# A change to a kernel

A Trainium2 kernel in raw Bass. Each change is traced through the code before it is run; then its result is given, and at the end why.

## The inputs

From the reference program:

~~~python
D_MODEL = 1024
BATCH = 1
SEQ = 512
DEPTH = 2
DEC_BATCH = 8
DEC_SEQ = 4
PAST_LEN = 4096
PAGE_SIZE = 128
MIX_WIDTH = D_MODEL
HEAD_DIM = 64
A_HEADS = 4
A_WIDTH = A_HEADS * HEAD_DIM
A_CHUNK = 128
B_GROUPS = 4
B_WIDTH = MIX_WIDTH // 4
CONV_W = 3
C_HEADS = 8
C_WIDTH = C_HEADS * HEAD_DIM
RET_CHUNK = 128
ROPE_BASE = 10000.0
D_FF = -(-8 * D_MODEL // (3 * 256)) * 256
IN_COLS = 2 * A_WIDTH + 3 * B_WIDTH + 4 * C_WIDTH
EPS = 1e-6
kernel_name = 'hybrid_gmlp_shortconv_retention_step'
_drawn_inputs = setup_inputs
def setup_inputs(seed: int = 0) -> dict:
    key = jax.random.key(seed)
    ks = jax.random.split(key, 24)
    nrm = jax.random.normal
    f32 = jnp.float32
    return {
        'x_prompt': nrm(ks[0], (BATCH, SEQ, D_MODEL), f32),
        'x_sample': nrm(ks[1], (DEC_BATCH, DEC_SEQ, D_MODEL), f32),
        'state_ret': nrm(ks[2], (DEPTH, DEC_BATCH, C_HEADS, HEAD_DIM, HEAD_DIM), f32),
        'state_conv': nrm(ks[3], (DEPTH, DEC_BATCH, CONV_W - 1, B_WIDTH), f32),
        'w_in': nrm(ks[4], (DEPTH, D_MODEL, IN_COLS), f32) * D_MODEL ** -0.5,
        'w_out': nrm(ks[5], (DEPTH, MIX_WIDTH, D_MODEL), f32) * MIX_WIDTH ** -0.5,
        'w_s': nrm(ks[6], (DEPTH, A_HEADS, A_CHUNK, A_CHUNK), f32) * A_CHUNK ** -0.5,
        'b_s': 1.0 + 0.1 * nrm(ks[7], (DEPTH, A_HEADS, A_CHUNK), f32),
        'ln_g': 1.0 + 0.05 * nrm(ks[8], (DEPTH, A_WIDTH), f32),
        'ln_b': 0.02 * nrm(ks[9], (DEPTH, A_WIDTH), f32),
        'conv_w': nrm(ks[10], (DEPTH, CONV_W, B_WIDTH), f32) * CONV_W ** -0.5,
        'g_pre_mix': 1.0 + 0.05 * nrm(ks[11], (DEPTH, D_MODEL), f32),
        'g_post_mix': 1.0 + 0.05 * nrm(ks[12], (DEPTH, D_MODEL), f32),
        'g_pre_ffn': 1.0 + 0.05 * nrm(ks[13], (DEPTH, D_MODEL), f32),
        'g_post_ffn': 1.0 + 0.05 * nrm(ks[14], (DEPTH, D_MODEL), f32),
        'w_gate': nrm(ks[15], (DEPTH, D_MODEL, D_FF), f32) * D_MODEL ** -0.5,
        'w_up': nrm(ks[16], (DEPTH, D_MODEL, D_FF), f32) * D_MODEL ** -0.5,
        'w_down': nrm(ks[17], (DEPTH, D_FF, D_MODEL), f32) * D_FF ** -0.5,
    }
def setup_inputs(seed=0):
    import zlib
    import numpy as np
    out = dict(_drawn_inputs(seed))
    spreads = {}
    factors = {'ln_b': 2.877}
    for name, (base, spread) in spreads.items():
        noise = np.random.default_rng([zlib.crc32(name.encode()), seed]).standard_normal(out[name].shape)
        drawn = base * np.exp(spread * noise) if base else spread * noise
        out[name] = __import__('jax').numpy.asarray(drawn.astype(out[name].dtype))
    for name, factor in factors.items():
        out[name] = (out[name] * factor).astype(out[name].dtype)
    return out
~~~

## The kernel

This version passes the check below. Parts that the changes do not touch are left out, as marked.

~~~python
from contextlib import ExitStack
import numpy as np
import concourse.bass as bass
from concourse import mybir
F32 = mybir.dt.float32
F32R = mybir.dt.float32r
ACT = mybir.ActivationFunctionType
ALU = mybir.AluOpType
P = 128
DEPTH, D, FF = 2, 1024, 2816
SEQ, DB, DS = 512, 8, 4
NS = DB * DS
T = SEQ + NS
H2 = T // 2
CH = 128
NC = SEQ // CH
HEADS, HD, AHEADS = 8, 64, 4
HP = HEADS // 2
# ... lines 19 to 23 left out
K01, K23, V01, V23, Q01, Q23, AV, AU, BB, BC, BX, G01, G23 = range(13)
WIN_COLUMNS = [7, 8, 9, 10, 5, 6, 1, 0, 2, 3, 4, 11, 12]
N_WIN = 2 * len(WIN_COLUMNS)
N_WOUT = 8
N_FFN = 4 * (FF // 256)
DOWN_K = [4, 4, 4, 4, 4, 2]
N_DOWN = 4 * len(DOWN_K)
OUT0, FFN0, DOWN0 = N_WIN, N_WIN + N_WOUT, N_WIN + N_WOUT + N_FFN
UNITS = DOWN0 + N_DOWN
# ... lines 33 to 38 stand in the diff
N_CONST = 576
T_DM, T_DMS, T_COS, T_SIN, T_QD, T_TRIL, T_TRILS = 0, 1024, 1280, 1824, 2368, 3008, 3136
N_TAB = 3168
def tables():
# ... lines 43 to 49 left out
    for hp in range(HP):
# ... lines 51 to 58 left out
    for hp in range(2):
# ... lines 60 to 67 left out
    same = (js[None] // DS == js[:, None] // DS) & (ds_ >= 0)
# ... lines 69 to 75 stand in the diff
    t[:, T_COS:T_COS + T] = np.cos(ang)
    t[:, T_SIN:T_SIN + T] = np.sin(ang) * sign
    qi = np.concatenate([j, js % DS]) + 1.0
    for hp in range(HP):
# ... lines 80 to 85 left out
class Signal:
    def __init__(self, sem, per_layer):
# ... lines 88 to 94 stand in the diff
        self.n += 1
        return self.n
def build(nc, x_prompt, x_sample, state_ret, state_conv, w_in, w_out, w_s, b_s, ln_g, ln_b, conv_w,
# ... lines 98 to 100 left out
    with ctx:
        at = [(nc.sbuf_base + 31) // 32 * 32]
        def sb(name, shape, dt=F32, where=None):
            size = 4 * int(np.prod(shape[1:]))
            if where is None:
                where = at[0]
                at[0] += (size + 31) // 32 * 32
            buf = nc.alloc_sbuf_tensor_at(name, shape, dt, offset=where)
            place[name] = where
            return buf
        place = {}
        cst = sb("cst", [P, N_CONST])
# ... lines 113 to 116 left out
        eps = sb("eps", [P, 1])
# ... lines 118 to 120 left out
        acc = sb("acc", [P, 2, T])
        E = [sb(f"evac{i}", [P, 2, T]) for i in range(2)]
# ... lines 123 to 132 left out
        at[0] = mix0
# ... lines 134 to 136 left out
        qo = sb("qo", [P, HP, T])
# ... lines 138 to 143 stand in the diff
        vexp = sb("vexp", [NS, 4, DB, HD], F32, place["probs"])
        sg = sb("sg", [P, HP, T])
# ... lines 146 to 148 left out
        a_u = sb("a_u", [P, 2, T])
# ... lines 150 to 160 left out
        ws_t = sb("ws_t", [P, AHEADS, CH])
# ... lines 162 to 170 left out
        at[0] = mix0
        xrow = sb("xrow", [P, NC + 1, D])
        ident = cst[:, C_ID:C_ID + P]
        ps = ctx.enter_context(nc.psum_tensor("ps", [P, 8, 512], F32))
        def sem(name):
            return ctx.enter_context(nc.semaphore(name))
        def signal(name, per=0):
            return Signal(sem(name), per)
# ... lines 179 to 189 left out
        tables_landed = signal("tables_landed", 16 * 13)
# ... lines 191 to 200 left out
        post_sq = signal("post_sq", 2 * 8)
# ... lines 202 to 207 left out
        win_done, win_out = signal("win_done", N_WIN // 2), signal("win_out", N_WIN)
        wide_done = signal("wide_done", 8)
        gate_done, gate_out = signal("gate_done", 11), signal("gate_out", 22)
# ... lines 211 to 223 stand in the diff
        z_made, z_last_made, z_rows_made = signal("z_made", 1), signal("z_last_made", 1), signal("z_rows_made", 1)
        b_made = signal("b_made", 1)
        ab_hi_made, ab_lo_made = signal("ab_hi_made", 2), signal("ab_lo_made", 2)
        values_spread, sample_state = signal("values_spread", 2), signal("sample_state", 4)
        silu_g = signal("silu_g", 2)
        c_made, c_hi_made, c_lo_made = signal("c_made", 2), signal("c_hi_made", 2), signal("c_lo_made", 2)
        y_stored = signal("y_stored")
        vec_own = Own(sem("vec_own"), VEC_OWN)
# ... lines 232 to 236 left out
        def alone(eng):
            eng.sem_inc(waits_carried, 1)
        def pair_done(eng, layer, half, done, n, pos, more=0):
# ... lines 240 to 243 left out
        def over(ap, shape):
            return ap.to_broadcast(shape)
        @block.sync
        def _(sp):
            def load(layer, pos, more, src, nk=4):
                s = pos % RING
                sp.wait_ge(w_used[s], USES[s] * layer + pos // RING + more + 1)
                alone(sp)
                sp.dma_start(w_raw[s][:, 0:nk, :], src).then_inc(w_landed[s], 16)
            def part(w, layer, k0, nk, c0):
                rows = w[bass.ds(layer, 1), P * k0:P * (k0 + nk), bass.ds(c0, 256)]
                return rows.rearrange("o (k p) c -> p (o k) c", p=P)
            with sp.Fori(0, DEPTH) as l:
# ... lines 257 to 265 stand in the diff
                            load(l, FFN0 + 2 * i + kh, j, part(w, l, 4 * kh, 4, j * 256))
# ... lines 267 to 270 left out
        def _(pool):
            pool.memset(ones[:], 1.0).then_inc(eps_set, 1)
            pool.memset(eps[:], EPS).then_inc(eps_set, 1)
            pool.dma_start(cst[:], const).then_inc(const_landed, 16)
# ... lines 275 to 319 left out
        def _(pe):
# ... lines 321 to 377 left out
            with pe.Fori(0, DEPTH) as l:
                task = [0]
                def task_done(ins):
                    ins.then_inc(mix_pe.sem, 1)
                    task[0] += 1
                def after(signal, n):
                    pe.wait_ge(signal.sem, signal.at(l, n))
                def setup_weights():
                    pe.wait_ge(tables_landed.sem, tables_landed.at(l, 16 * 13))
# ... lines 387 to 391 left out
                def setup_rows():
                    after(spatial_made, 1)
                    pe.wait_ge(r_pre_made.sem, r_pre_made.at(l, 2))
                    for hp in range(2):
                        pe.matmul(ps[:, 7, CH * hp:CH * hp + CH], cst[0:AHEADS, C_SEL + P * hp:C_SEL + P * hp + P],
# ... lines 397 to 408 stand in the diff
                        transpose(ps[:, bank, P * c:P * c + P], src[:, P * c:P * c + P], ident)
                    task_done(transpose(ps[0:NS, rows_bank, dst_c:dst_c + P], src[:, SEQ:T], ident))
                def turn_k(hp):
                    def free():
                        pe.wait_ge(roped.sem, roped.at(l, hp // 2 + 1))
                        after(*((k_tok_made, hp - 1) if hp >= 2 else (setup_read, 1)))
                    turn(kT[:, hp, :], 4 + hp % 2, P * hp, 6, free)
                def turn_v(hp):
                    def free():
                        pe.wait_ge(win_out.sem, win_out.at(l, 2 * (V01 + hp // 2) + 2))
                        if hp >= 2:
                            after(v_tok_made, hp - 1)
                        else:
                            after(k_tok_made, hp + 3)
                    turn(E[(V01 + hp // 2) % 2][:, hp % 2, :], 4 + hp % 2, P * hp, 7, free)
# ... lines 424 to 444 left out
                def attend(c):
# ... lines 446 to 449 left out
                    else:
# ... lines 451 to 456 stand in the diff
                        pe.matmul(out, v_tok[:, c, HD * h:HD * h + HD], probs[:, c % 2, by_parity(h), :],
# ... lines 458 to 460 left out
                    for h in range(HEADS):
                        rows = slice(HD * (h % 2), HD * (h % 2) + HD)
                        mm = pe.matmul(ps[rows, 7, HD * (h // 2):HD * (h // 2) + HD],
# ... lines 464 to 469 stand in the diff
                        mm = pe.matmul(ps[0:NS, 4 + h % 2, NS * (h // 2):NS * (h // 2) + NS], kT[rows, h // 2, SEQ:T],
                                       qo[rows, h // 2, SEQ:T], start=True, stop=True)
                    return mm
                def attend_s():
# ... lines 474 to 489 left out
                def state_s(r, banks):
                    after(values_spread, r + 1)
                    for i, hp in enumerate((2 * r, 2 * r + 1)):
                        for e in range(2):
                            h = 2 * hp + e
                            mm = pe.matmul(ps[HD * e:HD * e + HD, banks[i], 0:512],
                                           k_tok[0:NS, NC, HD * h:HD * h + HD],
                                           vexp[:, 2 * i + e].rearrange("p b e -> p (b e)"),
                                           start=True, stop=True)
                    task_done(mm)
# ... lines 500 to 518 left out
                def chunk_step(c):
                    def run():
                        attend(c)
                        if c == 0:
                            after(vn_read, 2)
                        elif c == 1:
                            after(mixed_read, 1)
                        elif c == 2:
                            after(mixed_read, 2)
                        if c < NC - 1:
                            task_done(scores(c + 1))
                        else:
                            after(probs_made, 4)
# ... lines 532 to 547 stand in the diff
                        if kh == 0 and pair:
                            pe.wait_ge(win_out.sem, win_out.at(l, 2 * (pair - 1) + half + 1))
                    unit(l, u, 0, range(4 * kh, 4 * kh + 4), from_h, 0, kh == 0, kh == 1,
                         win_done if kh else None, before,
# ... lines 552 to 587 stand in the diff
                        for kh in range(2):
                            def before(half, kh=kh, out=out):
                                if kh == 0:
                                    pe.wait_ge(out.sem, out.at(l, j * 2 + half + 1))
                            part = h_ready(l, 1, kh) if first and i == 0 else (lambda half: None)
                            unit(l, FFN0 + 2 * i + kh, j, range(4 * kh, 4 * kh + 4), from_h, i,
                                 kh == 0, kh == 1, done if kh else None, before, part)
                            if first and i == 0 and kh == 1:
# ... lines 596 to 602 stand in the diff
                    for g in range(2):
                        k0 = 0
                        for i, nk in enumerate(DOWN_K):
# ... lines 606 to 615 stand in the diff
                sum_squares(l, post_acc, 8, post_sum, (0, 1), (7, 8))
# ... lines 617 to 627 left out
        def _(act):
# ... lines 629 to 631 left out
            def split(layer, pos, more=0, nk=4):
                s = pos % RING
                act.wait_ge(w_landed[s], (USES[s] * layer + pos // RING + more + 1) * 16)
                act.activation(w_hi[s][:, 0:nk, :], w_raw[s][:, 0:nk, :], ACT.Copy).then_inc(w_hi_made[s], 1)
# ... lines 636 to 639 left out
            with act.Fori(0, DEPTH) as l:
                def after(signal, n):
                    act.wait_ge(signal.sem, signal.at(l, n))
# ... lines 643 to 662 left out
                def post_pair(norm, pair, gain, group, pos):
                    for half in range(2):
                        n = 8 * norm + 2 * pair + half
                        pair_done(act, l, half, wide_done, 4 * norm + pair + 1, pos)
                        for ct in range(2):
                            k = 2 * pair + ct
                            act.activation(y[:, k, cols(half)], ps[:, 4 * group + 2 * half + ct, 0:H2], ACT.Copy,
                                           scale=prm[:, gain + k:gain + k + 1]).then_inc(y_made.sem, 1)
                        if pair:
                            act.wait_ge(post_acc.sem, post_acc.at(l, n - 1))
                        act.activation(E[0][:, :, cols(half)], bank_pair(group, half), ACT.Square)\
                           .then_inc(post_sq.sem, 1)
                def post_roots(norm):
                    for half in range(2):
                        act.wait_ge(post_sum.sem, post_sum.at(l, 2 * norm + half + 1))
                        act.activation(r_post[:, 0, cols(half)], ps[:, half, 0:H2], ACT.Sqrt,
                                       bias=eps[:, 0:1], scale=1.0 / D).then_inc(post_root.sem, 1)
# ... lines 680 to 685 left out
                def swap(pair, n):
                    act.wait_ge(win_out.sem, win_out.at(l, 2 * pair + 2))
                    if n:
                        act.wait_ge(roped.sem, roped.at(l, n))
                    for qd_ in range(4):
                        to = 32 * (qd_ ^ 1)
# ... lines 692 to 710 stand in the diff
                       .then_inc(ln_rooted.sem, 1)
                for u in range(N_WIN):
                    split(l, u + LEAD)
                    pair, kh = u // 2, u % 2
# ... lines 715 to 722 left out
                    if u == 14:
# ... lines 724 to 735 stand in the diff
                        after(z_made, 1)
                        act.activation(z_last[:, :, 0:2], z_p[:, :, SEQ:SEQ + 2], ACT.Copy)
                        for ct in range(2):
# ... lines 739 to 777 stand in the diff
                pre_norm(1, G_PRE_FFN, updated)
                def ffn_pair(j, first):
# ... lines 780 to 783 left out
                    for half in range(2):
                        act.wait_ge(gate_out.sem, gate_out.at(l, j * 2 + half + 1 + 2))
# ... lines 786 to 816 left out
        def _(vec):
            vec.sem_inc(gate_out.sem, 2)
            vec.sem_inc(up_out.sem, 2)
            def split(layer, pos, more=0, nk=4):
                s = pos % RING
                vec.wait_ge(w_hi_made[s], USES[s] * layer + pos // RING + more + 1)
                vec.tensor_tensor(w_lo[s][:, 0:nk, :], w_raw[s][:, 0:nk, :], w_hi[s][:, 0:nk, :], ALU.subtract)\
                   .then_inc(w_lo_made[s], 1)
# ... lines 825 to 829 left out
            with vec.Fori(0, DEPTH) as l:
                vec_own.n = 0
                def after(signal, n):
                    vec.wait_ge(signal.sem, signal.at(l, n))
                def then(ins):
                    after(vec_own, vec_own.mark(ins))
# ... lines 836 to 864 left out
                def post_add(norm, pair, half):
                    n = 8 * norm + 2 * pair + half
                    vec.wait_ge(post_sq.sem, post_sq.at(l, n + 1) + 4)
                    if pair == 0:
                        vec.tensor_copy(acc[:, :, cols(half)], E[0][:, :, cols(half)]).then_inc(post_acc.sem, 1)
                    else:
                        vec.wait_ge(post_acc.sem, post_acc.at(l, n - 1))
                        vec.tensor_tensor(acc[:, :, cols(half)], acc[:, :, cols(half)], E[0][:, :, cols(half)],
                                          ALU.add).then_inc(post_acc.sem, 1)
# ... lines 874 to 896 left out
                def rope(pair, n, dst):
# ... lines 898 to 901 left out
                    vec.tensor_tensor(out, E[pair % 2][:], cos, ALU.mult)
                    vec.wait_ge(swapped.sem, swapped.at(l, n + 1))
# ... lines 904 to 910 stand in the diff
                            k_tok[:, 0:NC, P * hp + HD * e:P * hp + HD * e + HD],
                            ps[:, 4 + hp % 2, :].rearrange("p (c f) -> p c f", c=NC)[:, :, HD * e:HD * e + HD],
                            kdec[:, e:e + 1], None, ALU.mult)
                    ins.then_inc(k_tok_made.sem, 1)
                    if hp == HP - 1:
                        vec.tensor_tensor(
                            k_tok[0:NS, NC, :].rearrange("p (h d) -> p h d", h=HEADS),
# ... lines 918 to 925 stand in the diff
                def q_decay(c):
                    qdec = tab[:, T_QD:T_QD + 640].rearrange("p (q i) -> p q i", q=HP)
                    vec.tensor_tensor(qd[:], qo[:, :, P * c:P * c + P], qdec[:, :, 0:CH], ALU.mult).then_inc(q_decayed.sem, 1)
                def state_out(c):
                    upd = ps[:, 7, 0:HP * HD].rearrange("p (q e) -> p q e", q=HP)
                    if c == 0:
                        vec.tensor_copy(st_p[:], upd).then_inc(state_made.sem, 1)
                        return
# ... lines 934 to 939 stand in the diff
                    n_own = vec_own.mark(ins)
                    after(vec_own, n_own)
                    alone(vec)
                    for c in chunks:
                        ins = vec.bn_aggr(mv[0:m, c, :], bn[0:m, c, :])
                    ins.then_inc(ln_stats.sem, 1)
# ... lines 946 to 951 left out
                    ins.then_inc(vn_read.sem, 1)
# ... lines 953 to 957 left out
                for u in range(N_WIN):
                    split(l, u + LEAD)
# ... lines 960 to 989 stand in the diff
                                            ps[:, 7, 256 + 2 * DB * ct:256 + 2 * DB * (ct + 1)]
                                            .rearrange("p (b w) -> p b w", w=2))
                        vec.tensor_tensor(ws_s[:], ps[0:NS, 6, 0:NS * AHEADS].rearrange("p (h i) -> p h i", h=AHEADS),
                                               over(tab[0:NS, T_TRILS:T_TRILS + NS].rearrange("p (o i) -> p o i", o=1),
                                                    [NS, AHEADS, NS]), ALU.mult).then_inc(setup_read.sem, 1)
# ... lines 995 to 997 left out
                    if kh and pair in (Q01, Q23):
                        rope(pair, pair - Q01 + 2, qo)
# ... lines 1000 to 1019 stand in the diff
                                                    mixed[:, hp], over(bs[:, hp:hp + 1, :], [P, NC, CH]), ALU.add)
                        ins.then_inc(mixed_read.sem, 1)
# ... lines 1022 to 1035 stand in the diff
                        for ct in range(2):
                            ins = vec.tensor_tensor(z_s[:, ct, :, 2:],
                                                    zi[0][:, ct, SEQ:T].rearrange("p (b t) -> p b t", t=DS),
                                                    zi[1][:, ct, SEQ:T].rearrange("p (b t) -> p b t", t=DS), ALU.mult)
                        ins.then_inc(z_made.sem, 1)
                        after(z_made, 1)
                        out = E[BC % 2]
                        for tap in range(3):
                            for ct in range(2):
# ... lines 1045 to 1048 left out
                                for o, z in pairs:
                                    if tap == 0:
                                        ins = vec.tensor_scalar(o, z, w, None, ALU.mult)
                                    else:
                                        ins = vec.scalar_tensor_tensor(o, z, w, o, ALU.mult, ALU.add)
                            then(ins)
                        vec.tensor_tensor(b_b[:], b_b[:], out[:], ALU.mult).then_inc(b_made.sem, 1)
                        after(ab_hi_made, 1)
                        vec.tensor_tensor(a_lo[:], a_u[:], ab_hi[:, 0:2, :], ALU.subtract).then_inc(ab_lo_made.sem, 1)
# ... lines 1058 to 1064 stand in the diff
                    def expand(r):
# ... lines 1066 to 1070 left out
                        ins.then_inc(values_spread.sem, 1)
                    def state_s_out(r, banks):
                        for i, hp in enumerate((2 * r, 2 * r + 1)):
                            ins = vec.scalar_tensor_tensor(
                                st_s[:, hp].rearrange("p b e -> p (b e)"), st_s[:, hp].rearrange("p b e -> p (b e)"),
# ... lines 1076 to 1108 stand in the diff
                    split(l, FFN0 + 2, j)
                    split(l, FFN0 + 3, j)
# ... lines 1111 to 1116 left out
                    for half in range(2):
                        scaled_out(acc, 1, half, up_out, up_done, j + 1, FFN0 + 3, j)
                        vec.wait_ge(silu_made.sem, silu_made.at(l, j * 2 + half + 1))
                        vec.wait_ge(up_out.sem, up_out.at(l, j * 2 + half + 1 + 2))
                        vec.tensor_tensor(acc[:, :, cols(half)], acc[:, :, cols(half)], E[1][:, :, cols(half)],
                                          ALU.mult).then_inc(f_made.sem, 1)
# ... lines 1123 to 1161 left out
~~~

## The check

Each version is built for the chip and then run in the instruction-level simulator with its race detector on. The run must end, and the outputs must be finite and agree with the reference within bounds. A version can fail by a data race, a semaphore race, a deadlock, NaN or inf, wrong values, a read of memory that it has not written, or a refusal by the build. The simulator fills memory that was never written with NaN and refuses most reads of bytes that still belong to an earlier tile.

## Change 1, to the kernel above

~~~diff
--- before.py
+++ after.py
@@ -33,6 +33,16 @@
 RING = 4
 USES = [sum(1 for u in range(UNITS) if u % RING == s) for s in range(RING)]
 LEAD = 2
+TASKS_AFTER = {
+    1: ["setup_weights"], 2: ["setup_rows"], 3: ["turn_k0"], 4: ["turn_k1"], 5: ["turn_k2"], 6: ["turn_k3"],
+    7: ["turn_v0"], 8: ["turn_v1"], 9: ["turn_v2"], 10: ["turn_v3"], 13: ["scores0"], 14: ["turn_av"],
+    15: ["turn_av_s"], 16: ["chunk0"], 17: ["mix_tokens", "norm_o0"], 18: ["chunk1"],
+    19: ["mix_tokens_s", "norm_o1"], 20: ["chunk2"], 21: ["norm_o2"], 22: ["chunk3"],
+    23: ["attend_s", "norm_o3"], 24: ["norm_o4", "state_s0"], 25: ["state_s1"],
+}
+TASK = {name: n + 1 for n, name in enumerate(t for ts in TASKS_AFTER.values() for t in ts)}
+OUT_ORDER = [(0, 0), (1, 0), (0, 1), (1, 1), (2, 0), (2, 1), (3, 0), (3, 1)]
+OUT_LAST = {2: 0, 3: 1, 5: 2, 7: 3}
 G_PRE_MIX, G_POST_MIX, G_PRE_FFN, G_POST_FFN, CONV = 0, 8, 16, 24, 32
 NPRM = 38
 C_ID, C_BLK, C_CDEC, C_CDECS, C_KDEC, C_KDECS, C_BMASK, C_REP, C_SEL = 0, 128, 256, 260, 264, 272, 280, 288, 320
@@ -69,7 +79,7 @@
     dms = np.where(same[None], np.exp(log_g[:, None, None] * np.maximum(ds_, 0)[None]), 0) * scale
     t[:NS, T_DMS:T_DMS + 256] = dms[order].transpose(1, 0, 2).reshape(NS, -1)
     half = HD // 2
-    inv = f(10000.0) ** (-np.arange(half, dtype=f) / f(half))
+    inv = (10000.0 ** (-np.arange(half) / half)).astype(f)
     pos = np.concatenate([np.arange(SEQ), np.tile(4096 + np.arange(DS), DB)]).astype(f)
     ang = (pos[None] * inv[j % half][:, None]).astype(f)
     sign = np.where((j // half) % 2 == 0, -1.0, 1.0)[:, None]
@@ -88,7 +98,7 @@
         self.sem, self.per, self.n = sem, per_layer, 0
     def at(self, layer, n):
         return layer * self.per + n
-VEC_OWN = 36
+VEC_OWN = 37
 class Own(Signal):
     def mark(self, ins):
         ins.then_inc(self.sem, 1)
@@ -138,6 +148,7 @@
         c_lo = sb("c_lo", [P, HP, T], F32R, place["qo"])
         kT = sb("kT", [P, HP, T])
         qd = sb("qd", [P, HP, CH], F32, place["r_post"])
+        rn = sb("rn", [P, 2, HP, CH], F32, place["acc"])
         qds = sb("qds", [P, HP, NS])
         probs = sb("probs", [P, 2, HEADS, CH])
         ws_in = sb("ws_in", [P, AHEADS, CH], F32, place["probs"])
@@ -211,13 +222,14 @@
         up_done, up_out = signal("up_done", 11), signal("up_out", 22)
         silu_made, f_made = signal("silu_made", 22), signal("f_made", 22)
         f_hi_made, f_lo_made = signal("f_hi_made", 22), signal("f_lo_made", 22)
-        mix_pe = signal("mix_pe", 23)
+        mix_pe = signal("mix_pe", len(TASK))
         swapped = signal("swapped", 4)
         roped = signal("roped", 4)
         v_tok_made, k_tok_made = signal("v_tok_made", 5), signal("k_tok_made", 5)
         spatial_made, setup_read = signal("spatial_made", 1), signal("setup_read", 1)
         probs_made, q_decayed, state_made = signal("probs_made", 5), signal("q_decayed", 4), signal("state_made", 4)
-        o_made, o_squared, o_rooted = signal("o_made", 5), signal("o_squared", 1), signal("o_rooted", 2)
+        o_made, o_squared, o_rooted = signal("o_made", 5), signal("o_squared", 5), signal("o_rooted", 5)
+        o_normed = signal("o_normed", 5)
         ln_stats, ln_rooted = signal("ln_stats", 2), signal("ln_rooted", 2)
         vn_read, vn_made = signal("vn_read", 2), signal("vn_made", 2)
         mixed_read, a_made = signal("mixed_read", 2), signal("a_made", 2)
@@ -257,9 +269,8 @@
                 for i, c in enumerate(WIN_COLUMNS):
                     for kh in range(2):
                         load(l, 2 * i + kh, 0, part(w_in, l, 4 * kh, 4, 256 * c))
-                for c in range(4):
-                    for kh in range(2):
-                        load(l, OUT0 + 2 * c + kh, 0, part(w_out, l, 4 * kh, 4, 256 * c))
+                for n, (c, kh) in enumerate(OUT_ORDER):
+                    load(l, OUT0 + n, 0, part(w_out, l, 4 * kh, 4, 256 * c))
                 with sp.Fori(0, FT // 2) as j:
                     for i, w in enumerate((w_gate, w_up)):
                         for kh in range(2):
@@ -397,12 +408,10 @@
                                   bs_row[:], start=True, stop=True)
                         transpose(ps[:, 7, 256 + 2 * DB * hp:256 + 2 * DB * (hp + 1)],
                                   sc_in[:, P * hp:P * hp + P], ident[0:2 * DB, 0:2 * DB])
-                    for h in range(AHEADS):
-                        for b in range(DB):
-                            mm = pe.matmul(ps[0:NS, 6, NS * h + DS * b:NS * h + DS * b + DS],
-                                           cst[0:DS, C_REP:C_REP + NS], ws_t[0:DS, h, 0:DS],
-                                           start=True, stop=True)
-                    task_done(mm)
+                    first = ws_t[0:DS, :, 0:DS].rearrange("p h (o t) -> p h o t", o=1)
+                    task_done(pe.matmul(ps[0:NS, 6, 0:AHEADS * NS].rearrange("p (h b t) -> p h b t", h=AHEADS, t=DS),
+                                        cst[0:DS, C_REP:C_REP + NS], over(first, [DS, AHEADS, DB, DS]),
+                                        start=True, stop=True))
                 def turn(src, bank, dst_c, rows_bank, free):
                     free()
                     for c in range(NC):
@@ -451,6 +460,7 @@
                         after(q_decayed, c)
                         after(state_made, c)
                         after(o_made, c)
+                        after(o_rooted, c)
                     for h in range(HEADS):
                         rows = slice(HD * (h % 2), HD * (h % 2) + HD)
                         out = ps[rows, 6, P * (h // 2):P * (h // 2) + P]
@@ -464,6 +474,14 @@
                                        k_tok[:, c, HD * h:HD * h + HD], v_tok[:, c, HD * h:HD * h + HD],
                                        start=True, stop=True)
                     return mm
+                def norm_o(c):
+                    n = HP * CH if c < NC else HP * NS
+                    after(o_squared, c + 1)
+                    after(state_made, min(c + 1, NC))
+                    if c == NC:
+                        after(o_rooted, NC)
+                    task_done(pe.matmul(ps[:, 7, 0:n], cst[:, C_BLK:C_BLK + P],
+                                        rn[:, c % 2].rearrange("p q i -> p (q i)")[:, 0:n], start=True, stop=True))
                 def scores_s():
                     for h in range(HEADS):
                         rows = slice(HD * (h % 2), HD * (h % 2) + HD)
@@ -532,16 +550,16 @@
                             alone(pe)
                             task_done(scores_s())
                     return run
-                tasks = {
-                    0: setup_weights, 1: setup_rows,
-                    3: lambda: turn_k(0), 4: lambda: turn_k(1), 5: lambda: turn_k(2), 6: lambda: turn_k(3),
-                    7: lambda: turn_v(0), 8: lambda: turn_v(1), 9: lambda: turn_v(2), 10: lambda: turn_v(3),
-                    13: first_scores, 14: turn_av, 15: turn_av_s,
-                    16: chunk_step(0), 17: mix_tokens, 18: chunk_step(1), 19: mix_tokens_s,
-                    20: chunk_step(2), 22: chunk_step(3), 23: attend_s,
-                    24: lambda: state_s(0, (4, 5)),
-                    25: lambda: state_s(1, (6, 7)),
-                }
+                tasks = {"setup_weights": setup_weights, "setup_rows": setup_rows, "scores0": first_scores,
+                         "turn_av": turn_av, "turn_av_s": turn_av_s, "mix_tokens": mix_tokens,
+                         "mix_tokens_s": mix_tokens_s, "attend_s": attend_s,
+                         "state_s0": lambda: state_s(0, (4, 5)), "state_s1": lambda: state_s(1, (6, 7))}
+                for n in range(4):
+                    tasks[f"turn_k{n}"] = lambda n=n: turn_k(n)
+                    tasks[f"turn_v{n}"] = lambda n=n: turn_v(n)
+                    tasks[f"chunk{n}"] = chunk_step(n)
+                for n in range(NC + 1):
+                    tasks[f"norm_o{n}"] = lambda n=n: norm_o(n)
                 for u in range(N_WIN):
                     pair, kh = u // 2, u % 2
                     def before(half, u=u, pair=pair, kh=kh):
@@ -552,36 +570,25 @@
                          h_ready(l, 0, kh) if pair == 0 else (lambda half: None))
                     if u == 1:
                         sum_squares(l, pre_acc, 0, pre_sum, (7, 6), (6, 8))
-                        tasks[0]()
-                        tasks[1]()
-                    elif u in tasks and u > 1:
-                        tasks[u]()
-                after(o_squared, 1)
-                after(sample_state, 4)
-                pe.wait_ge(win_out.sem, win_out.at(l, N_WIN))
-                for hp in range(HP):
-                    pe.matmul(ps[:, 4 + hp, 0:SEQ], cst[:, C_BLK:C_BLK + P], E[hp // 2][:, hp % 2, 0:SEQ],
-                              start=True, stop=True)
-                    mm = pe.matmul(ps[:, 0, NS * hp:NS * hp + NS], cst[:, C_BLK:C_BLK + P],
-                                   E[hp // 2][:, hp % 2, SEQ:T], start=True, stop=True)
-                task_done(mm)
-                assert task[0] == mix_pe.per, task[0]
-                after(o_rooted, 2)
-                alone(pe)
-                with pe.Fori(0, 2) as it:
-                    for g in range(2):
-                        for kh in range(2):
-                            def before(half, g=g, kh=kh):
-                                if kh == 0:
-                                    pe.wait_ge(post_sq.sem, post_sq.at(l, it * 4 + 2 * g + half) + 1)
-                            if g == 0 and kh == 0:
-                                after(ab_hi_made, 2)
-                                after(ab_lo_made, 2)
-                            if g == 0 and kh == 1:
-                                after(c_hi_made, 2)
-                                after(c_lo_made, 2)
-                            unit(l, OUT0 + 2 * g + kh, it, range(4 * kh, 4 * kh + 4), from_mix, g,
-                                 kh == 0, kh == 1, wide_done if kh else None, before)
+                    for name in TASKS_AFTER.get(u, []):
+                        tasks[name]()
+                        assert task[0] == TASK[name]
+                for n, (pair, kh) in enumerate(OUT_ORDER):
+                    def before(half, pair=pair, kh=kh):
+                        if kh == 0:
+                            pe.wait_ge(post_sq.sem, post_sq.at(l, 2 * pair + half) + 1)
+                    if n == 0:
+                        pe.wait_ge(win_out.sem, win_out.at(l, N_WIN))
+                        after(ab_hi_made, 2)
+                        after(ab_lo_made, 2)
+                    if n == 1:
+                        after(sample_state, 4)
+                        after(o_rooted, 5)
+                    if n == 2:
+                        after(c_hi_made, 2)
+                        after(c_lo_made, 2)
+                    unit(l, OUT0 + n, 0, range(4 * kh, 4 * kh + 4), from_mix, pair % 2,
+                         kh == 0, kh == 1, wide_done if kh else None, before)
                 sum_squares(l, post_acc, 0, post_sum, (0, 1), (7, 8))
                 def ffn_pair(j, first):
                     for i, (done, out) in enumerate(((gate_done, gate_out), (up_done, up_out))):
@@ -596,7 +603,6 @@
                                 sum_squares(l, pre_acc, 8, pre_sum, (4, 5), (6, 8))
                                 pe.wait_ge(pre_root.sem, pre_root.at(l, 4))
                 ffn_pair(0, True)
-                alone(pe)
                 with pe.Fori(1, FT // 2) as j:
                     ffn_pair(j, False)
                 with pe.Fori(0, 2) as it:
@@ -606,10 +612,11 @@
                             def before(half, g=g, i=i):
                                 if i == 0:
                                     pe.wait_ge(post_sq.sem, post_sq.at(l, it * 4 + 8 + 2 * g + half) + 1)
-                            if g == 0 and i == 0:
-                                pe.wait_ge(f_lo_made.sem, f_lo_made.at(l, 22))
-                                pe.wait_ge(gate_out.sem, gate_out.at(l, 24))
-                                pe.wait_ge(up_out.sem, up_out.at(l, 24))
+                            if g == 0:
+                                pe.wait_ge(f_lo_made.sem, f_lo_made.at(l, min(22, 4 * i + 4)))
+                            if i == 0:
+                                out = up_out if g else gate_out
+                                pe.wait_ge(out.sem, out.at(l, 24))
                             unit(l, DOWN0 + 6 * g + i, it * 3, range(k0, k0 + nk), from_f, g,
                                  i == 0, i == len(DOWN_K) - 1, wide_done if i == len(DOWN_K) - 1 else None, before)
                             k0 += nk
@@ -692,19 +699,28 @@
                         ins = act.activation(acc[to:to + 32], E[pair % 2][32 * qd_:32 * qd_ + 32], ACT.Copy)
                     ins.then_inc(swapped.sem, 1)
                 def v_tok_out(hp):
-                    after(mix_pe, 7 + hp)
+                    after(mix_pe, TASK[f"turn_v{hp}"])
                     act.activation(v_tok[:, 0:NC, P * hp:P * hp + P],
                                    ps[:, 4 + hp % 2, :].rearrange("p (c f) -> p c f", c=NC), ACT.Copy)\
                        .then_inc(v_tok_made.sem, 1)
                     if hp == HP - 1:
                         act.activation(v_tok[0:NS, NC, :], ps[0:NS, 7, :], ACT.Copy).then_inc(v_tok_made.sem, 1)
-                def o_out(c, task):
-                    after(mix_pe, task)
+                def o_out(c):
+                    after(mix_pe, TASK[f"chunk{c}" if c < NC else "attend_s"])
+                    m = CH if c < NC else NS
+                    o = ps[:, 6, 0:HP * m].rearrange("p (q i) -> p q i", q=HP)
+                    if c >= 2:
+                        after(o_normed, c - 1)
+                    squares = rn[:, c % 2].rearrange("p q i -> p (q i)")[:, 0:HP * m]
+                    act.activation(squares, ps[:, 6, 0:HP * m], ACT.Square).then_inc(o_squared.sem, 1)
                     if c:
                         after(q_decayed, c)
-                    act.activation(qo[:, :, P * c:P * c + P],
-                                   ps[:, 6, :].rearrange("p (q i) -> p q i", q=HP), ACT.Copy)\
-                       .then_inc(o_made.sem, 1)
+                    act.activation(qo[:, :, CH * c:CH * c + m], o, ACT.Copy).then_inc(o_made.sem, 1)
+                def o_root(c):
+                    after(mix_pe, TASK[f"norm_o{c}"])
+                    n = HP * (CH if c < NC else NS)
+                    act.activation(rn[:, c % 2].rearrange("p q i -> p (q i)")[:, 0:n], ps[:, 7, 0:n], ACT.Sqrt,
+                                   bias=eps[:, 0:1]).then_inc(o_rooted.sem, 1)
                 def ln_root(m, chunks, n):
                     after(ln_stats, n)
                     act.activation(rstd[0:m, chunks], mv[0:m, chunks, 1], ACT.Sqrt, bias=eps[0:m, 0:1])\
@@ -724,12 +740,11 @@
                         ln_root(P, slice(0, NC), 1)
                     if u == 15:
                         ln_root(NS, slice(NC, NC + 1), 2)
-                    if u == 16:
-                        o_out(0, 14)
-                    if u == 18:
-                        o_out(1, 16)
+                    if u in (16, 18, 20, 22):
+                        o_out((u - 16) // 2)
+                    if u in (17, 19, 21, 23):
+                        o_root((u - 17) // 2)
                     if u == 20:
-                        o_out(2, 18)
                         after(a_made, 2)
                         act.activation(ab_hi[:, 0:2, :], a_u[:], ACT.Copy).then_inc(ab_hi_made.sem, 1)
                     if u == 21:
@@ -739,39 +754,23 @@
                             ins = act.activation(z_last[:, ct, 2:].rearrange("p (b w) -> p b w", w=2),
                                                  z_s[:, ct, :, DS:DS + 2], ACT.Copy)
                         ins.then_inc(z_last_made.sem, 1)
-                    if u == 22:
-                        o_out(3, 19)
                     if u == 23:
-                        after(mix_pe, 20)
-                        after(q_decayed, 4)
-                        act.activation(qo[:, :, SEQ:T], ps[:, 6, 0:HP * NS].rearrange("p (q i) -> p q i", q=HP),
-                                       ACT.Copy).then_inc(o_made.sem, 1)
+                        o_out(NC)
                         after(b_made, 1)
                         act.activation(ab_hi[:, 2:4, :], b_b[:], ACT.Copy).then_inc(ab_hi_made.sem, 1)
+                    if u == 24:
+                        o_root(NC)
                     if kh and pair in (G01, G23):
                         act.wait_ge(win_out.sem, win_out.at(l, 2 * pair + 2))
                         act.activation(sg[:, 2 * (pair - G01):2 * (pair - G01) + 2, :],
                                                        E[pair % 2][:], ACT.Silu).then_inc(silu_g.sem, 1)
-                after(silu_g, 2)
-                after(o_made, 5)
-                act.activation(E[0][:], qo[:, 0:2, :], ACT.Square)
-                act.activation(E[1][:], qo[:, 2:4, :], ACT.Square).then_inc(o_squared.sem, 1)
-                after(mix_pe, 23)
-                for hp in range(HP):
-                    act.activation(E[hp // 2][:, hp % 2, 0:SEQ], ps[:, 4 + hp, :], ACT.Sqrt, bias=eps[:, 0:1])
-                    ins = act.activation(E[hp // 2][:, hp % 2, SEQ:T], ps[:, 0, NS * hp:NS * hp + NS],
-                                         ACT.Sqrt, bias=eps[:, 0:1])
-                    if hp % 2:
-                        ins.then_inc(o_rooted.sem, 1)
                 for i in range(2):
                     after(c_made, i + 1)
                     act.activation(c_hi[:, 2 * i:2 * i + 2, :], qo[:, 2 * i:2 * i + 2, :], ACT.Copy).then_inc(c_hi_made.sem, 1)
-                for pair in range(4):
-                    for kh in range(2):
-                        split(l, OUT0 + 2 * pair + kh + LEAD)
-                    if pair == 0:
-                        after(c_lo_made, 2)
-                    post_pair(0, pair, G_POST_MIX, pair % 2, OUT0 + 2 * pair + 1)
+                for n in range(N_WOUT):
+                    split(l, OUT0 + n + LEAD)
+                    if n in OUT_LAST:
+                        post_pair(0, OUT_LAST[n], G_POST_MIX, OUT_LAST[n] % 2, OUT0 + n)
                 post_roots(0)
                 def updated(pair, half):
                     act.wait_ge(x_updated.sem, x_updated.at(l, 4 * (pair // 2) + 2 * half + pair % 2 + 1))
@@ -904,7 +903,7 @@
                     then(vec.tensor_tensor(acc[:], acc[:], sin, ALU.mult))
                     vec.tensor_tensor(out, out, acc[:], ALU.add).then_inc(roped.sem, 1)
                 def k_tok_out(hp):
-                    after(mix_pe, 3 + hp)
+                    after(mix_pe, TASK[f"turn_k{hp}"])
                     kdec = cst[:, C_KDEC + 2 * hp:C_KDEC + 2 * hp + 2]
                     for e in range(2):
                         ins = vec.tensor_scalar(
@@ -918,8 +917,8 @@
                             ps[0:NS, 6, :].rearrange("p (h d) -> p h d", h=HEADS),
                             over(cst[0:NS, C_KDECS:C_KDECS + HEADS].rearrange("p (h o) -> p h o", o=1),
                                  [NS, HEADS, HD]), ALU.mult).then_inc(k_tok_made.sem, 1)
-                def probs_out(c, task):
-                    after(mix_pe, task)
+                def probs_out(c):
+                    after(mix_pe, TASK[f"chunk{c - 1}" if c else "scores0"])
                     vec.tensor_tensor(probs[:, c % 2].rearrange("p h i -> p (h i)"),
                                            ps[:, 4:6, :].rearrange("p b i -> p (b i)"),
                                            tab[:, T_DM:T_DM + 1024], ALU.mult).then_inc(probs_made.sem, 1)
@@ -934,6 +933,14 @@
                     dec = over(cst[:, C_CDEC:C_CDEC + HP].rearrange("p (q o) -> p q o", o=1), [P, HP, HD])
                     then(vec.tensor_tensor(st_p[:], st_p[:], dec, ALU.mult))
                     vec.tensor_tensor(st_p[:], st_p[:], upd, ALU.add).then_inc(state_made.sem, 1)
+                def o_norm(c):
+                    m = CH if c < NC else NS
+                    r = rn[:, c % 2].rearrange("p q i -> p (q i)")[:, 0:HP * m]
+                    oo = qo[:, :, CH * c:CH * c + m]
+                    after(o_rooted, c + 1)
+                    then(vec.reciprocal(r, r))
+                    vec.tensor_tensor(oo, oo, r.rearrange("p (q i) -> p q i", q=HP), ALU.mult)\
+                       .then_inc(o_normed.sem, 1)
                 def layer_norm(chunks, src, m, n):
                     for c in chunks:
                         ins = vec.bn_stats(bn[0:m, c, :], src(c))
@@ -960,30 +967,30 @@
                     pair, kh = u // 2, u % 2
                     if u == 1:
                         recip_pre(0)
+                        vec.wait_ge(tables_landed.sem, tables_landed.at(l, 16 * 13))
                     if kh:
                         if pair in (V01, V23):
                             vec.wait_ge(swapped.sem, swapped.at(l, pair - V01 + 1))
                         if pair in (Q01, Q23):
-                            after(mix_pe, 8 + 2 * (pair - Q01))
+                            after(mix_pe, TASK["turn_v1" if pair == Q01 else "turn_v3"])
                         if pair == AV:
                             vec.wait_ge(swapped.sem, swapped.at(l, 3))
                         if pair == BC:
                             vec.wait_ge(swapped.sem, swapped.at(l, 4))
                         if pair == BX:
-                            after(mix_pe, 13)
+                            after(mix_pe, TASK["turn_av_s"])
                         dst = {AU: a_u, BB: b_b}.get(pair, E[pair % 2])
                         for half in range(2):
                             scaled_out(dst, 0, half, win_out, win_done, pair + 1, 2 * pair + 1)
                         vec.wait_ge(win_out.sem, win_out.at(l, 2 * pair + 2))
-                    if u == 1:
-                        vec.wait_ge(tables_landed.sem, tables_landed.at(l, 16 * 13))
+                    if u == 2:
                         vec.wait_ge(z_zeroed.sem, z_zeroed.at(l, 1))
-                        after(mix_pe, 1)
+                        after(mix_pe, TASK["setup_weights"])
                         vec.tensor_tensor(ws_t[:], ps[:, 4, :].rearrange("p (h i) -> p h i", h=AHEADS),
                                                over(tab[:, T_TRIL:T_TRIL + P].rearrange("p (o i) -> p o i", o=1),
                                                     [P, AHEADS, CH]), ALU.mult).then_inc(spatial_made.sem, 1)
                         vec.tensor_copy(ln[:].rearrange("p a c -> p (a c)"), ps[:, 5, :])
-                        after(mix_pe, 2)
+                        after(mix_pe, TASK["setup_rows"])
                         vec.tensor_copy(bs[:].rearrange("p a c -> p (a c)"), ps[:, 7, 0:256])
                         for ct in range(2):
                             vec.tensor_copy(z_s[:, ct, :, 0:2],
@@ -1000,20 +1007,22 @@
                     if 3 <= u <= 6:
                         k_tok_out(u - 3)
                     if u == 13:
-                        probs_out(0, 11)
+                        probs_out(0)
                     if u == 14:
-                        after(mix_pe, 12)
+                        after(mix_pe, TASK["turn_av"])
                         layer_norm(range(NC), lambda c: ps[:, 6 + c // 2, 256 * (c % 2):256 * (c % 2) + 256], P, 1)
                     if u == 15:
-                        after(mix_pe, 13)
+                        after(mix_pe, TASK["turn_av_s"])
                         layer_norm(range(NC, NC + 1), lambda c: ps[0:NS, 4, 0:AW], NS, 2)
                     if u in (16, 18, 20):
                         c = (u - 16) // 2
-                        probs_out(c + 1, (14, 16, 18)[c])
+                        probs_out(c + 1)
                         q_decay(c + 1)
                         state_out(c)
+                    if u in (17, 19, 21, 23):
+                        o_norm((u - 17) // 2)
                     if u == 17:
-                        after(mix_pe, 15)
+                        after(mix_pe, TASK["mix_tokens"])
                         mixed = ps[:, 4:6, :].rearrange("p h (c i) -> p h c i", c=NC)
                         for hp in range(2):
                             ins = vec.tensor_tensor(E[1][:, hp, 0:SEQ].rearrange("p (c i) -> p c i", c=NC),
@@ -1022,14 +1031,14 @@
                         after(mixed_read, 1)
                         vec.tensor_tensor(a_u[:, :, 0:SEQ], a_u[:, :, 0:SEQ], E[1][:, :, 0:SEQ], ALU.mult).then_inc(a_made.sem, 1)
                     if u == 19:
-                        after(mix_pe, 17)
+                        after(mix_pe, TASK["mix_tokens_s"])
                         for hp in range(2):
-                            ins = vec.tensor_tensor(acc[:, hp, 0:NS].rearrange("p (b t) -> p b t", t=DS),
+                            ins = vec.tensor_tensor(E[0][:, hp, 0:NS].rearrange("p (b t) -> p b t", t=DS),
                                                     ps[:, 4, NS * hp:NS * hp + NS].rearrange("p (b t) -> p b t", t=DS),
                                                     over(bs[:, hp:hp + 1, 0:DS], [P, DB, DS]), ALU.add)
                         ins.then_inc(mixed_read.sem, 1)
                         after(mixed_read, 2)
-                        vec.tensor_tensor(a_u[:, :, SEQ:T], a_u[:, :, SEQ:T], acc[:, :, 0:NS], ALU.mult).then_inc(a_made.sem, 1)
+                        vec.tensor_tensor(a_u[:, :, SEQ:T], a_u[:, :, SEQ:T], E[0][:, :, 0:NS], ALU.mult).then_inc(a_made.sem, 1)
                     if u == 21:
                         zi = [E[BC % 2], E[BX % 2]]
                         vec.tensor_tensor(z_p[:, :, 2:], zi[0][:, :, 0:SEQ], zi[1][:, :, 0:SEQ], ALU.mult)
@@ -1058,7 +1067,7 @@
                         qdec = tab[:, T_QD:T_QD + 640].rearrange("p (q i) -> p q i", q=HP)
                         vec.tensor_tensor(qds[:], qo[:, :, SEQ:T], qdec[:, :, CH:CH + NS], ALU.mult).then_inc(q_decayed.sem, 1)
                     if u == 22:
-                        after(mix_pe, 19)
+                        after(mix_pe, TASK["chunk3"])
                         state_out(3)
                         vec.tensor_tensor(probs_s[:].rearrange("p (e q) i -> p e (q i)", e=2), ps[0:NS, 4:6, 0:HP * NS],
                                           tab[0:NS, T_DMS:T_DMS + 256].rearrange("p (e r) -> p e r", e=2), ALU.mult).then_inc(probs_made.sem, 1)
@@ -1076,33 +1085,32 @@
                                 cst[:, C_CDECS + hp:C_CDECS + hp + 1], ps[:, banks[i], 0:512], ALU.mult, ALU.add)
                             ins.then_inc(sample_state.sem, 1)
                     if u == 23:
-                        after(mix_pe, 20)
+                        after(mix_pe, TASK["attend_s"])
                         vec.tensor_copy(z_rows[:], ps[0:2 + 2 * DB, 5, 0:BW]).then_inc(z_rows_made.sem, 1)
                         expand(0)
                         after(ab_hi_made, 2)
                         vec.tensor_tensor(b_lo[:], b_b[:], ab_hi[:, 2:4, :], ALU.subtract).then_inc(ab_lo_made.sem, 1)
                     if u == 24:
-                        after(mix_pe, 21)
+                        o_norm(NC)
+                        after(mix_pe, TASK["state_s0"])
                         expand(1)
                         state_s_out(0, (4, 5))
                     if u == 25:
-                        after(mix_pe, 22)
+                        after(mix_pe, TASK["state_s1"])
                         state_s_out(1, (6, 7))
                 for i in range(2):
-                    after(o_rooted, i + 1)
+                    after(silu_g, i + 1)
                     oo = qo[:, 2 * i:2 * i + 2, :]
-                    then(vec.reciprocal(E[i][:], E[i][:]))
-                    then(vec.tensor_tensor(oo, oo, E[i][:], ALU.mult))
                     vec.tensor_tensor(oo, oo, sg[:, 2 * i:2 * i + 2, :], ALU.mult).then_inc(c_made.sem, 1)
                 for i in range(2):
                     after(c_hi_made, i + 1)
                     vec.tensor_tensor(c_lo[:, 2 * i:2 * i + 2, :], qo[:, 2 * i:2 * i + 2, :],
                                       c_hi[:, 2 * i:2 * i + 2, :], ALU.subtract).then_inc(c_lo_made.sem, 1)
-                for pair in range(4):
-                    for kh in range(2):
-                        split(l, OUT0 + 2 * pair + kh + LEAD)
+                for n in range(N_WOUT):
+                    split(l, OUT0 + n + LEAD)
                     for half in range(2):
-                        post_add(0, pair, half)
+                        if n in OUT_LAST:
+                            post_add(0, OUT_LAST[n], half)
                 update(0)
                 pre_norm(1, G_PRE_FFN)
                 def ffn_pair(j, first):
~~~

### Trace

1. The diff, in order.
 - Task tables, `OUT_ORDER`, `OUT_LAST`.
 - `inv` is computed in double, then cast.
 - `VEC_OWN` 36 to 37.
 - `rn` laid on `acc`.
 - `mix_pe` per `len(TASK)`, `o_squared` and `o_rooted` per 5, new `o_normed`.
 - Weight load order for w_out.
 - One matmul for the 32 small ones in `setup_rows` (bank 6).
 - `o_rooted` wait in `attend`; new `norm_o` (bank 7).
 - Task dispatch, `setup_rows` after unit 2; the out-projection unrolled; one `alone(pe)` removed; finer waits before the down projection.
 - ACT: `o_out`, `o_root`, the tail removed.
 - VectorE: `o_norm`, setup moved to u == 2, `E[0]` instead of `acc` at u == 19, the tail shortened.

2. Counts. `TASK` numbers: setup 1-2, k 3-6, v 7-10, scores0 11, av 12, av_s 13, chunk0 14, mix_tokens 15, norm_o0 16, chunk1 17, mix_tokens_s 18, norm_o1 19, chunk2 20, norm_o2 21, chunk3 22, attend_s 23, norm_o3 24, norm_o4 25, state_s 26-27. `assert task[0] == TASK[name]` follows each one. Own marks: the removed tail had 2 x 2 `then`, and `o_norm` adds one for each of 5 trips, so 36 - 4 + 5 = 37, as declared. `o_squared`, `o_rooted` and `o_normed` each get five increments per layer.

3. Setup. Does vec at u == 2 wait on a PE that waits on vec? PE unit 2 needs `win_out` of pair 0, made by vec at u == 1. `setup_rows` then waits for `spatial_made`, which vec increments at u == 2 after only `setup_weights`. `turn_k0` follows at u == 3 behind `setup_read`. No cycle. `rope` for K01 now precedes the setup reads and uses cos/sin; the `tables_landed` wait moved to u == 1 ahead of it. Where `sc_in` and `bs_row` lie is left out, so an overlap with `kT` cannot be judged.

4. The merged matmul. Output column is 32h + 4b + t, the same as `NS * h + DS * b + t`; the moving operand is `ws_t[0:4, h, t]` with a step of 0 over b. It has 128 columns, within one bank, partitions come from dim 0, and the values are those of the 32 matmuls.

5. `rn` on `acc`: 2 x 4 x 128 x 4 = 4096 bytes against 2 x 544 x 4 = 4352. Last earlier use of `acc` is `rope` of Q23 at u == 11; the first `Square` waits for chunk0, whose inputs come from the roped q. The u == 19 user of `acc` moved to `E[0]`: AV's contents there are consumed by turn_av (12) and turn_av_s (13), vec waits for 18, and BX overwrites only at u == 21. AU, BB and BC go to `a_u`, `b_b` and `E[1]`. Free.

6. Bank 7, c = 0: chunk0 puts its state update there; `state_out(0)` reads it and raises `state_made` to 1; `norm_o(0)` waits for that and `o_squared` 1, and writes 512 columns; `o_root(0)` reads; chunk1 waits `after(o_rooted, 1)` before its own update. c = 3: `state_made` 4, `o_squared` 4. c = 4: `state_made` min(5, 4) = 4 and the extra `after(o_rooted, 4)` covers `o_root(3)`. Is state_s1, which writes banks 6 and 7 after only `values_spread` 2, ordered with `o_root(4)`? `expand(1)` stands after `o_norm(NC)`, which waited for `o_rooted` 5; ACT is strict FIFO by the Trainium skill (TensorE page), so its earlier reads of bank 6 precede as well. Ordered.

7. Slots of `rn`: c = 2 waits `o_normed` 1, c = 3 waits 2, c = 4 waits 3, always the previous user of that slot. PE reads before `o_root` overwrites, through `mix_pe`. For c = 4, 128 columns are written, multiplied, rooted and inverted as 4 x 32, the same layout throughout. `qo` chunk c is overwritten only after chunk c's task and `q_decayed` c.

8. Deadlock, late trips. u == 23: ACT runs `o_root(3)` before `o_out(NC)`; `norm_o3` follows attend_s on PE and needs only `o_squared` 4 from u == 22. Then `o_out(4)` needs `o_normed` 3, from vec at u == 21. vec at u == 23 runs `o_norm(3)`, then waits `ab_hi_made` 2 behind `o_out(4)`. Splits run two units ahead. No cycle; u == 17, 19 and 21 have the same shape.

9. A same-engine read after write: the final `oo * sg` reads what `o_norm(4)` wrote with no wait on `o_normed`. The Trainium skill (VectorE page) says the drain does not make this safe. Does another wait close it? After `o_norm(4)`, vec issues `expand(1)`, which raises `values_spread`; PE waits for 2, runs state_s1, and vec waits for `TASK["state_s1"]` at u == 25. VectorE is strict FIFO, so `o_norm(4)` is finished by then. Closed by that round trip.

10. Out-projection. Loads use `OUT_ORDER` by position, and so do units. n = 0 writes banks 0-3 after `win_out` 26; n = 1 writes banks 4-7 after `sample_state` 4 and `o_rooted` 5; the c half starts at n = 2 behind `c_hi_made` and `c_lo_made`. kh = 1 follows kh = 0 in the same group's own banks. `wide_done` rises at n = 2, 3, 5, 7, matching `OUT_LAST`. `post_sq`: pair 2 needs one square beyond the offset 4 for half 0 and two for half 1, made after n = 2; PE n = 4 needs the split ACT does at n = 2 first. The removed `c_lo_made` wait on ACT is implied by `wide_done` from unit n = 2. The writes to `E[0]` come after `Silu` on ACT.

11. Down projection. Chunk i takes k-tiles 4i to 4i + 3, pairs 2i and 2i + 1, so 4i + 4 `f_lo_made`; i = 5 gives 22. Group 0 waits `gate_out` 24 and group 1 `up_out` 24, including the start value 2. The removed `alone(pe)` had a unit's matmuls in front of it, not an open wait.

12. Weighing: no fault follows from the printed lines. The riskiest new access is state_s1 writing banks 6 and 7 behind ACT's reads, closed by `after(o_rooted, c + 1)` in `o_norm(NC)` ahead of `expand(1)`. The hidden placements of the setup inputs leave a small doubt. The forecast is a pass.

Verdict before the run: it passes the check (chance of passing: 83 in 100).

### Result

The version passed the check.

## Why change 1 passed

A near version failed with a data race:

~~~text
RaceCondition: Single-core race (core 0)
READ(tab_78) without proper synchronization with prior op WRITE(tab_78) that updates tables_landed to 16, but this READ only waited on tables_landed >= 0. The prior op is SDMA packets on SWDGE queue 0 (qPoolDynamic) engines 0,1,2,3,4,5,6,7,8,9,10,11,12,13,14,15 (#11 on engine 0).
Prior Instruction I-658 :  PL DMACopy out=[dt.float32@tab_78_set:[[3168, 128], [1, 3168]]] in=[dt.float32@in_table_set:[[3168, 128], [1, 3168]]] queue=qPoolDynamic mode=Copy oob_is_err=True cce_op=AluOpType.bypass single_packet=False ant_dge_precooked=False  update:S[tables_landed]+=16
[cut]
~~~

From that version to this one:

~~~diff
--- before.py
+++ after.py
@@ -968,4 +968,5 @@
                     if u == 1:
                         recip_pre(0)
+                        vec.wait_ge(tables_landed.sem, tables_landed.at(l, 16 * 13))
                     if kh:
                         if pair in (V01, V23):
@@ -984,5 +985,4 @@
                         vec.wait_ge(win_out.sem, win_out.at(l, 2 * pair + 2))
                     if u == 2:
-                        vec.wait_ge(tables_landed.sem, tables_landed.at(l, 16 * 13))
                         vec.wait_ge(z_zeroed.sem, z_zeroed.at(l, 1))
                         after(mix_pe, TASK["setup_weights"])
~~~

The easiest place to break was moving the setup reads from `if u == 1:` to `if u == 2:`. The first VectorE use of `tab` need not move with them: `rope` for K01 multiplies by `cos` and `sin`. Its call and those definitions are left out, so u == 1 is inferred from `roped` being awaited in `turn_k` and `swapped` from pair V01 on.

In the near version `vec.wait_ge(tables_landed.sem, tables_landed.at(l, 16 * 13))` moved into the u == 2 block, behind that rope. Its message says a READ of `tab_78` "only waited on tables_landed >= 0" while the load `I-658` adds 16. The printed part of the message does not name the reader; likely it is K01's rope.

No other printed wait covers it: rope waits for `swapped`, which follows `win_out` of pair 0, and PE waits for `tables_landed` in `setup_weights` only after unit 1. The kernel before the change had the wait in its u == 1 setup block. This version places it after `recip_pre(0)` at u == 1, before `if kh:`, and passes.

The rule comes from the message: a read that nothing else orders behind the load must follow a wait for the load's increments. The DMA skill page agrees: data has landed only at the full count.

On a chip. No chip run of this version is shown, and a pass in the simulator leaves that open.

The trace in hindsight. Step 3 decided it, naming the wait "moved to u == 1 ahead of it"; the wait was at u == 1 before the change too, and only moved ahead of `if kh:`. Its "after only `setup_weights`" is too narrow: before `spatial_made` vec also waits for `z_zeroed`, whose source is not printed.

Step 1: "one `alone(pe)` removed" is wrong: two go, one before the out-projection's `pe.Fori(0, 2)` and one after `ffn_pair(0, True)`; step 11 treats only the second.

Step 8: `norm_o3` "needs only `o_squared` 4" is wrong: it also waits for `state_made` 4, as step 6 says; `state_out(3)` at u == 22 supplies it, so no cycle.

Step 3 rests on left-out lines for rope's place, and step 8's "same shape" on the unprinted `mix_tokens` and `mix_tokens_s`. The pass settles, in the simulator, the doubt over `sc_in` and `bs_row`.

To carry over. When a setup block that carries a DMA completion wait moves to a later loop trip, look for every read of the loaded buffer on that engine between the old place and the new one, and check that the wait still precedes the first.
